# A change to a kernel

A Trainium2 kernel in raw Bass. Each change is traced through the code before it is run; then its result is given, and at the end why.

## The inputs

From the reference program:

~~~python
D_MODEL = 1024
BATCH = 1
SEQ = 256
DEPTH = 2
D_MIX = D_MODEL
HEAD_DIM = 64
A_HEADS = 4
A_WIDTH = A_HEADS * HEAD_DIM
A_CHUNK = 128
B_HEADS = 8
B_DK = 64
B_DV = 64
B_WIDTH = B_HEADS * B_DV
B_CONV = 4
B_CHUNK = 64
C_HEADS = 4
C_DK = 32
C_DV = 64
C_KEY = C_HEADS * C_DK
C_WIDTH = C_HEADS * C_DV
C_RANK = 16
C_TAU = 16.0
C_CHUNK = 64
D_FF = 2816
ALPHA = (2.0 * DEPTH) ** 0.25
BETA_INIT = (8.0 * DEPTH) ** -0.25
EPS = 1e-5
SPLITS = (A_WIDTH, A_WIDTH,
          3 * B_WIDTH, B_WIDTH, B_HEADS, B_HEADS,
          C_KEY, C_KEY, C_WIDTH, C_WIDTH, C_RANK)
D_IN = sum(SPLITS)
DEPTH_2 = 1
MIX_WIDTH = D_MODEL
A_WIDTH_2 = MIX_WIDTH // 2
B_WIDTH_2 = MIX_WIDTH - A_WIDTH_2
A_HEADS_2 = A_WIDTH_2 // HEAD_DIM
B_HEADS_2 = B_WIDTH_2 // (2 * HEAD_DIM)
DIL_PATTERNS = ((128, 1), (512, 4), (2048, 16))
BAND_BLOCK = 128
Q_BLOCK = 128
N_EXPERTS = 32
TOP_K = 4
D_FF_2 = D_MODEL
SWIGLU_LIMIT = 7.0
SWIGLU_ALPHA = 1.702
MOE_BLOCK = 128
RMS_EPS = 1e-6
def setup_inputs(seed=0):
    out = dict(first_inputs(seed))
    for name, value in second_inputs(seed + 1).items():
        if name != "x":
            out[name + "_2"] = value
    return out
def setup_inputs(seed=0):
    import zlib
    import numpy as np
    out = dict(_drawn_inputs(seed))
    spreads = {}
    factors = {'sgu_ln_g': 5.6,
     'sgu_ln_b': 8.0,
     'gla_gate_up': 2.705,
     'gla_gate_b': 5.015,
     'gla_norm_g': 2.787,
     'norm1_g_2': 3.433,
     'a_q_norm_g_2': 8.0,
     'a_k_norm_g_2': 8.0,
     'b_q_norm_g_2': 6.852,
     'b_k_norm_g_2': 6.672,
     'lambda_q1_2': 62.232,
     'lambda_k1_2': 200.0,
     'lambda_q2_2': 3.185,
     'diff_norm_g_2': 4.298,
     'b_router_2': 17.279,
     'b_gate_up_2': 38.856,
     'b_down_2': 48.944,
     'norm2_g_2': 2.814}
    for name, (base, spread) in spreads.items():
        noise = np.random.default_rng([zlib.crc32(name.encode()), seed]).standard_normal(out[name].shape)
        drawn = base * np.exp(spread * noise) if base else spread * noise
        out[name] = jnp.asarray(drawn.astype(out[name].dtype))
    for name, factor in factors.items():
        out[name] = (out[name] * factor).astype(out[name].dtype)
    return out
~~~

## The kernel

This version passes the check below. Parts that the changes do not touch are left out, as marked.

~~~python
import math
from contextlib import ExitStack
import concourse.bass as bass
from concourse import mybir
F32 = mybir.dt.float32
ALU = mybir.AluOpType
ACT = mybir.ActivationFunctionType
AX = mybir.AxisListType.X
P = 128
RING = 6
GROUPS = ((8, 4), (18, 4))
EXTRA = sum(n for _, n in GROUPS)
SLOT = 2048
# ... lines 14 to 31 left out
        self.engine, self.sem, self.n = engine, sem, 0
# ... lines 33 to 50 left out
class Chip:
    def __init__(self, nc, D, T):
# ... lines 53 to 59 left out
        self.psum = nc.alloc_psum_tensor("banks", [P, 8, 512], F32)
        w = Words(self.memory, 0, words)
        self.ident = w.take(P)
# ... lines 63 to 96 left out
    def issue(self, sp, loads, lo, hi):
        for n in range(lo, min(hi, len(loads))):
            if n >= RING:
                sp.wait_ge(self.used, n - RING + 1)
            src = loads[n]
# ... lines 102 to 110 stand in the diff
ADA_BLOCK, ADA_ROWS, ADA_FIRST = 1536, 8, 2
def ffn_order(steps):
    order = [("gu", 0, 0), ("gu", 0, 1), ("gu", 1, 0), ("gu", 1, 1), ("y", 0)]
    for ft in range(steps):
# ... lines 115 to 131 left out
def take_over(chip, s, sp, rows, mod):
# ... lines 133 to 137 left out
    for i, v in enumerate((g, b)):
        sp.dma_start(chip.norm_gb[:, i, :], v[l:l + 1, :].to_broadcast([P, chip.D])).then_inc(s["norm_gb"], 16)
# ... lines 140 to 144 left out
    for tt in range(chip.NT):
# ... lines 146 to 150 left out
def post_norm(chip, s, gamma_beta, y_done, skip, eps, free_bank, between):
# ... lines 152 to 159 left out
    def vector(dve, chain):
# ... lines 161 to 177 left out
        def last_blocks(tt, lo=4, hi=8):
            dve.wait_ge(s["x_turned"], 2 * tt + 2)
            for k in range(lo, hi):
                m = nc.vector.tensor_scalar(chip.xT[:, k, tt * P:tt * P + P], chip.psum[:, 2 * tt + 1, (k % 4) * P:(k % 4) * P + P],
                                            gbT[:, 0, k:k + 1], gbT[:, 1, k:k + 1], ALU.mult, ALU.add)
            if hi == 8:
                m.then_inc(s["xT_new"], 1)
# ... lines 185 to 192 left out
        last_blocks(0, 4, 6)
# ... lines 194 to 197 left out
        last_blocks(0, 6, 8)
        last_blocks(1)
    def tensor(pe):
        for tt in range(2):
            if tt:
                between(pe)
            for h in range(2):
# ... lines 205 to 208 left out
                for k in range(4 * h, 4 * h + 4):
                    m = nc.tensor.transpose(chip.psum[:, 2 * tt + h, (k % 4) * P:(k % 4) * P + P],
                                            x[:, tt, k * P:k * P + P], chip.ident)
                m.then_inc(s["x_turned"], 1)
        fill(chip, free_bank, 3)
# ... lines 214 to 239 left out
def ffn_phase(chip, s, spent, l, loads, base, F, FT, gamma_beta, skip, room, b_ada, rows_before, mod_before, on_gpsimd=None, columns=()):
    nc, D, KD, NT = chip.nc, chip.D, chip.KD, chip.NT
    STEPS, C = F // FT, FT // P
    gate, hidden = (chip.tmp[:, i, :].rearrange("p (t n) -> p t n", t=NT)[:, :, 0:FT] for i in range(2))
    w = Words(room, 0, room.shape[1])
    pairs = w.take(2 * 4 * SLOT).rearrange("p (b s q n) -> p b s q n", b=2, s=2, q=2)
    down_rows = w.take(2 * 2 * SLOT).rearrange("p (b s n) -> p b s n", b=2, s=2)
# ... lines 247 to 249 left out
    psum = chip.psum
# ... lines 251 to 258 left out
    def split_place(i):
# ... lines 260 to 262 left out
        return [down_rows[:, ft % 2, part, :] for part in range(2)]
# ... lines 264 to 277 left out
    with nc.Block() as block:
# ... lines 279 to 295 left out
        def _(pe):
# ... lines 297 to 306 left out
            def gate_up(ft, tt):
                if tt == 0:
                    pe.wait_ge(chip.used, base + load_gu(ft) + 2)
                pe.wait_ge(s["hidden"], NT * (ft - 1) + tt + 1)
# ... lines 311 to 318 left out
            def turn(ft):
                pe.wait_ge(s["hidden"], NT * ft + NT)
                if ft >= 2:
                    pe.wait_ge(s["hidden_low"], ft - 1)
                for tt in range(NT):
                    for c in range(C):
                        j = tt * C + c
                        m = nc.tensor.transpose(psum[:, TURN + ft % 2, j * P:j * P + P],
                                                hidden[:, tt, c * P:c * P + P], chip.ident)
                m.then_inc(s["turned"], 1)
            def product(ft, tt, c, hp, wp, h):
                rows = down_rows[:, ft % 2, wp, :].rearrange("p (c n) -> p c n", c=C)
# ... lines 331 to 379 left out
        def _(act):
# ... lines 381 to 383 left out
            def silu(ft, tt):
                act.wait_ge(s[f"gu{tt}"], ft + 1)
                if ft:
                    act.wait_ge(s["hidden"], NT * (ft - 1) + tt + 1)
# ... lines 388 to 411 left out
        def _(dve):
# ... lines 413 to 426 left out
            def product(ft, tt):
# ... lines 428 to 430 left out
                tt_op(hidden[:, tt, :], gate[:, tt, :], psum[:, GU + tt, FT:2 * FT], ALU.mult)\
                    .then_inc(s["hidden"], 1)
# ... lines 433 to 460 left out
FFN = "columns acc_zero acc_bias mod_row mod_stored pchain gu0 gu1 x_lead lead hidden hidden_lead hidden_low turned gate down chain " + POST_NORM
def masks(chip, pool, chain):
# ... lines 463 to 467 left out
    for m, cols in ((chip.chunk.rearrange("p (c n) -> p c n", c=2), 64), (chip.chunk_ones, P)):
        chain(keep_where(out=m, in_=m, compare_op=ALU.is_ge, fill=0.0, base=0,
                         pattern=[[-64, 2], [0, cols]], channel_multiplier=1))
        chain(keep_where(out=m, in_=m, compare_op=ALU.is_ge, fill=0.0, base=63,
                         pattern=[[64, 2], [0, cols]], channel_multiplier=-1))
    chain(nc.gpsimd.tensor_copy(chip.chunk_col, chip.chunk[:, 0:P:64]))
    chain(keep_where(out=chip.incl, in_=chip.chunk, compare_op=ALU.is_ge, fill=0.0, base=0,
                     pattern=[[1, P]], channel_multiplier=-1))
    chain(keep_where(out=chip.later, in_=chip.chunk, compare_op=ALU.is_gt, fill=0.0, base=0,
# ... lines 477 to 482 left out
    own_half(chip.ident64, chip.ident)
# ... lines 484 to 486 left out
    for q in range(6):
# ... lines 488 to 492 left out
        chain(keep_where(out=m, in_=m, compare_op=ALU.is_ge, fill=0.0, base=0,
                         pattern=[[-2 * half, P // (2 * half)], [0, half]], channel_multiplier=1))
        chain(keep_where(out=m, in_=m, compare_op=ALU.is_ge, fill=0.0, base=half - 1,
# ... lines 496 to 499 left out
    chain(keep_where(out=m, in_=m, compare_op=ALU.is_ge, fill=0.0, base=0,
                     pattern=[[-32, 4], [0, 64]], channel_multiplier=1))
    chain(keep_where(out=m, in_=m, compare_op=ALU.is_ge, fill=0.0, base=31,
                     pattern=[[32, 4], [0, 64]], channel_multiplier=-1))
def constants(chip, s, x_in, c_in, loads):
    nc, NT = chip.nc, chip.NT
    c_rows = chip.norm_gb[0:8, 0, 0:P]
    with nc.Block() as block:
        @block.gpsimd
        def _(pool):
            chain = Chain(pool, s["chain"])
            keep_where = nc.gpsimd.affine_select
            chain(nc.gpsimd.memset(chip.ident, 0.0))
            keep_where(out=chip.ident, in_=chip.ident, compare_op=ALU.not_equal, fill=1.0, base=0,
                       pattern=[[-1, P]], channel_multiplier=1).then_inc(s["ident"], 1)
# ... lines 515 to 525 left out
        def _(pe):
            pe.wait_ge(s["x"], 16)
            pe.wait_ge(s["ident"], 1)
            for tt in range(NT):
                for k in range(chip.KD):
                    m = nc.tensor.transpose(chip.psum[:, 2 * tt + k // 4, (k % 4) * P:(k % 4) * P + P],
                                            chip.x[:, tt, k * P:k * P + P], chip.ident)
# ... lines 533 to 535 left out
            nc.tensor.transpose(chip.psum[:, 4, 0:8], c_rows, chip.ident[0:8, 0:8]).then_inc(s["turned"], 1)
# ... lines 537 to 551 left out
def each_col(v, n):
    return v.unsqueeze(2).to_broadcast([v.shape[0], v.shape[1], n])
def each_block(v, a):
    return v.unsqueeze(1).to_broadcast([v.shape[0], a, v.shape[1]])
# ... lines 556 to 568 left out
MIX = ("mod_row mod_stored chain pchain small par_turned par sgu_wT zeros unit evac conv silu back tok "
# ... lines 570 to 582 left out
def mix_phase(chip, s, spent, l, loads, base, par, gamma_beta, skip, room, rows_before, mod_before):
    nc, D, KD, NT = chip.nc, chip.D, chip.KD, chip.NT
    psum, ident = chip.psum, chip.ident
# ... lines 586 to 621 left out
    S = w.take(512).rearrange("p (b g v) -> p b g v", b=2, g=4)
# ... lines 623 to 647 left out
    with nc.Block() as block:
# ... lines 649 to 692 left out
        def _(pe):
# ... lines 694 to 717 left out
            def back(t, bank):
                pe.wait_ge(s["silu"], t + 1)
                for tt in range(NT):
# ... lines 721 to 728 left out
                    m.then_inc(s["back"], 1)
# ... lines 730 to 747 left out
            def cumulate():
                pe.wait_ge(s["lg"], 1)
                for tt in range(NT):
                    bank = psum[:, 7 - tt, :]
# ... lines 752 to 1113 left out
        def _(dve):
            chain = Chain(dve, s["chain"])
            tt_op, ts, stt, cp = nc.vector.tensor_tensor, nc.vector.tensor_scalar, nc.vector.scalar_tensor_tensor, nc.vector.tensor_copy
# ... lines 1117 to 1136 left out
            def take_back(t, bank):
                for n in (2 * t, 2 * t + 1):
                    dve.wait_ge(s["back"], n + 1)
                    cp(qkv[:, n % 2, 512 * t:512 * t + 512], psum[:, bank + n % 2, :]).then_inc(s["tok"], 1)
# ... lines 1141 to 1178 left out
            def gated(tt):
# ... lines 1180 to 1215 left out
            ts(lg[:, :, 8:136], lg[:, :, 8:136], -1 / 16, None, ALU.mult).then_inc(s["lg"], 1)
# ... lines 1217 to 1255 left out
            chain(ts(q_rn, q_rn, 64 ** -0.5, None, ALU.mult))
# ... lines 1257 to 1323 left out
            for n in range(2 * NT):
# ... lines 1325 to 1341 left out
                elif n == 2:
                    gated(0)
            squares(1)
            gated(1)
# ... lines 1346 to 1357 left out
class Routed:
    def __init__(self, chip, w):
        self.x = chip.x
        self.gates = w.take(chip.NT * NE).rearrange("p (t e) -> p t e", t=chip.NT)
# ... lines 1362 to 1364 left out
        self.gainT, self.shiftT, self.scaleT = (w.take(chip.KD) for _ in range(3))
# ... lines 1366 to 1391 left out
def add_x(chip, tt, h):
    chip.nc.tensor.matmul(chip.psum[:, ACC + 2 * tt + h, :], chip.ident, chip.x[:, tt, h * 512:h * 512 + 512], start=True, stop=True,
# ... lines 1394 to 1402 left out
class AttendRoom:
    def __init__(self, chip, parts, later, words, routed):
# ... lines 1405 to 1411 left out
        self.gatesT = w.take(chip.T)
# ... lines 1413 to 1429 left out
        self.ones, self.before = w.take(P), w.take(P)
# ... lines 1431 to 1445 left out
def attend_phase(chip, s, spent, routed, room, par, loads, base, n_project, b_down, mod_row, w_gate_up, b_gate_up, w_down, rows_before):
    nc, D, KD, NT = chip.nc, chip.D, chip.KD, chip.NT
    psum, ident = chip.psum, chip.ident
# ... lines 1449 to 1470 left out
    with nc.Block() as block:
        @block.sync
        def _(sp):
            row = lambda v: v[0:1, :].to_broadcast([P, v.shape[1]])
            column = lambda v: v.rearrange("a (k p) -> p (a k)", p=P)
            small = [(room.dg, row(diff_g)), (room.br, row(b_router)),
                     (room.wr, w_router[0:1, :, :].rearrange("a (k p) e -> p (a k) e", p=P)),
                     (routed.gate2, mod_row[0:1, 5 * D:6 * D].to_broadcast([P, D]))]
# ... lines 1479 to 1484 left out
            thin += [(dst.rearrange("p (j c) -> p j c", c=2), by_pair(src)) for dst, src in
                     ((routed.gainT, norm2[0:1, :]), (routed.scaleT, mod_row[0:1, 4 * D:5 * D]),
                      (routed.shiftT, mod_row[0:1, 3 * D:4 * D]))]
# ... lines 1488 to 1495 left out
            sp.dma_start(room.gate1, mod_row[0:1, 2 * D:3 * D].to_broadcast([P, D])).then_inc(s["gate1"], 16)
# ... lines 1497 to 1524 left out
        def _(pool):
            chain = Chain(pool, s["pchain"])
            sel = nc.gpsimd.affine_select
# ... lines 1528 to 1535 left out
            chain(sel(out=room.count[:, P:2 * P], in_=room.count[:, P:2 * P], compare_op=ALU.is_ge, fill=0.0, base=0,
                      pattern=[[1, P]], channel_multiplier=-1))
            pool.wait_ge(s["count"], 1)
            for m, fill in ((room.count, 0.0), (room.far, FAR)):
                for a, n, start in ((0, P, 0), (P, 2 * P, P)):
                    chain(sel(out=m[:, a:a + n], in_=m[:, a:a + n], compare_op=ALU.is_ge, fill=fill, base=start,
# ... lines 1542 to 1547 left out
            chain(sel(out=room.before, in_=room.before, compare_op=ALU.is_gt, fill=0.0, base=0,
# ... lines 1549 to 1553 left out
            for i in range(P // NE):
                chain(nc.gpsimd.memset(chip.bias_halves[i * NE:i * NE + NE, CAP * (i % 2):CAP * (i % 2) + CAP], 1.0))
# ... lines 1556 to 1558 left out
        def _(pe):
            mm = nc.tensor.matmul
            def row_sums():
                fill(chip, 3, 5)
# ... lines 1563 to 1589 left out
            def turn_heads(n):
# ... lines 1591 to 1593 left out
                bank = (4, 6, 0, 2)[n]
                for tt in range(NT):
                    for g in range(4):
                        m = nc.tensor.transpose(psum[:, bank + tt, g * P:g * P + P], heads(n)[:, tt, g * P:g * P + P], ident)
# ... lines 1598 to 1613 left out
            def turn_w(n):
# ... lines 1615 to 1618 left out
                for c in range(2 if n < STEPS else 1):
                    for b in range(3):
                        m = nc.tensor.transpose(psum[:, pair(n) + c, b * P:b * P + P], t_buf[:, n % 2, c, b * P:b * P + P], ident)
# ... lines 1622 to 1634 left out
            def turn_a():
                pe.wait_ge(s["o"], STEPS)
                for tt in range(NT):
                    for i in range(STEPS):
                        m = nc.tensor.transpose(psum[:, 4 + tt, i * P:i * P + P], o_rows(i)[:, tt, :], ident)
                m.then_inc(s["mix_turned"], 1)
            def turn_b(i):
# ... lines 1642 to 1645 left out
                for tt in range(NT):
                    m = nc.tensor.transpose(psum[:, pair(STEPS + i) + 1, tt * P:tt * P + P], o_rows(STEPS + i)[:, tt, :], ident)
# ... lines 1648 to 1663 left out
            fill(chip, 3, 8)
# ... lines 1665 to 1727 left out
            def turn_x(tt, h):
                pe.wait_ge(s["x_new"], 1 if tt == 0 else 2 + h)
                for k in range(4 * h, 4 * h + 4):
                    m = nc.tensor.transpose(psum[:, 4 + 2 * tt + h, (k % 4) * P:(k % 4) * P + P],
                                            chip.x[:, tt, k * P:k * P + P], ident)
# ... lines 1733 to 1744 left out
            turn_x(1, 1)
            logits(0, 0)
            logits(0, 1)
            logits(1, 0)
# ... lines 1749 to 1754 stand in the diff
            mm(psum[:, 5, NE:2 * NE], room.before, routed.chosen[:, 1, 0:NE], start=True, stop=False)
            mm(psum[:, 5, NE:2 * NE], room.ones, routed.chosen[:, 0, 0:NE], start=False, stop=True)\
                .then_inc(s["route_mm"], 1)
# ... lines 1758 to 1764 stand in the diff
            def lead(u):
                if u % 2 == 0:
                    chip.arrived(act, base + u // 2)
                if u >= 4:
# ... lines 1769 to 1774 left out
            def evac(t):
                act.wait_ge(s["split_used"], 4 * t + 4)
                bank = 2 * (t % 2)
                copy(proj[:, :, 512 * t:512 * t + 512], psum[:, bank:bank + 2, :]).then_inc(s["evac"], 1)
# ... lines 1779 to 1786 left out
            def take_keys(kind):
                act.wait_ge(s["heads_turned"], 2 * kind + 2)
                bank = (6, 2)[kind]
                copy(kT[kind].rearrange("p g (t n) -> p t g n", t=NT),
                     psum[:, bank:bank + 2, :].rearrange("p t (g n) -> p t g n", g=4)).then_inc(s["k_T"], 1)
# ... lines 1792 to 1918 left out
            for tt in range(NT):
                m = func(routed.gates[:, tt, :], room.logit[:, tt, 0:NE], ACT.Exp, bias=st[:, 10 + tt:11 + tt])
# ... lines 1921 to 1924 left out
        def _(dve):
            chain = Chain(dve, s["chain"])
            tt_op, ts, stt, cp = nc.vector.tensor_tensor, nc.vector.tensor_scalar, nc.vector.scalar_tensor_tensor, nc.vector.tensor_copy
# ... lines 1928 to 1943 left out
            def count_hits(bits):
                chain(ts(room.dmask, room.distance, bits, None, ALU.bitwise_and))
                chain(ts(room.hit, room.dmask, 0, None, ALU.is_equal))
# ... lines 1947 to 1951 left out
            def small_ones():
# ... lines 1953 to 1957 left out
                stt(routed.gainT, routed.scaleT, 1.0, routed.gainT, ALU.add, ALU.mult)
                chain(ts(room.dg, room.dg, 1.0 - LAMBDA_INIT, None, ALU.mult))
            def router_shift():
                chain(ts(room.cst, room.wr[:, 0, :], shift2T[:, 0:1], None, ALU.mult))
# ... lines 1962 to 1966 left out
            def finish_count():
                dve.wait_ge(s["ln_out"], 1)
                chain(ts(room.count, room.count, 0.0, FAR, ALU.is_equal, ALU.mult))
# ... lines 1970 to 1972 left out
                chain(ts(st[:, 24:25], st[:, 24:25], LAMBDA_INIT, None, ALU.subtract))
# ... lines 1974 to 1985 left out
            def take_queries(kind):
                dve.wait_ge(s["heads_turned"], 2 * kind + 1)
                bank = (4, 0)[kind]
                for tt in range(NT):
                    m = ts(qT[kind][:, :, tt * P:tt * P + P], psum[:, bank + tt, :].rearrange("p (g n) -> p g n", g=4),
                           room.gains[:, 2 * kind:2 * kind + 1], None, ALU.mult)
                m.then_inc(s["q_T"], 1)
            def soft(n):
# ... lines 1994 to 2008 left out
                ts(peak(n), peak(n), -ATT_SCALE, None, ALU.mult).then_inc(s["t_max"], 1)
            def weigh(n):
# ... lines 2011 to 2013 left out
                chain(ts(part[:, 2:4], part[:, 2:4], st[:, 24:25], None, ALU.mult))
                for tt, (a, b) in enumerate(PIECES):
                    m = ts(e[:, 0, a:b], e[:, 0, a:b], part[:, tt:tt + 1], None, ALU.mult)
# ... lines 2017 to 2079 left out
            ts(room.hit, room.count, 1.0, None, ALU.max).then_inc(s["ln_in"], 1)
# ... lines 2081 to 2140 left out
            def last_blocks(tt):
                dve.wait_ge(s["x_turned"], 2 * tt + 2)
                for k in range(4, 8):
                    m = ts(chip.xT[:, k, tt * P:tt * P + P], psum[:, 5 + 2 * tt, (k - 4) * P:(k - 3) * P],
# ... lines 2145 to 2153 stand in the diff
            logit = room.logit
            for tt in range(NT):
                m = stt(logit[:, tt, 0:NE], psum[:, 4, tt * NE:tt * NE + NE], st[:, 4 + tt:5 + tt], room.cst, ALU.mult, ALU.add)
            chain(m)
# ... lines 2158 to 2161 left out
            ts(st[:, 10:10 + NT], hst[:, 0:16:8], -1.0, None, ALU.mult)
# ... lines 2163 to 2167 left out
            ts(routed.chosen[:, :, 0:NE], room.marked[:, :, 0:NE], MARK, None, ALU.is_equal).then_inc(s["rank"], 1)
            dve.wait_ge(s["rank"], 1)
            tt_op(routed.scaled[:, :, 0:NE], routed.chosen[:, :, 0:NE], each_col(st[:, 4:4 + NT], NE), ALU.mult)
            dve.wait_ge(s["route_mm"], 1)
            cp(routed.place[:, :, 0:NE], psum[:, 5, 0:2 * NE].rearrange("p (t e) -> p t e", t=NT))
            dve.wait_ge(s["r_exp"], 1)
ROUTED_WORDS = 3450 + 72
# ... lines 2175 to 2181 stand in the diff
        eng.wait_ge(sem, value)
def first_experts_loads(w_gate_up):
    return [gate_up_rows(w_gate_up, 0, k).unsqueeze(1) for k in range(RING)]
D_EXPERT = 1024
HALF = D_EXPERT // 2
EXPERT_WORDS = 2 * CAP + 256 + 256 + 3 * HALF + 2 * 8 * CAP + HALF + 3
LATE_WORDS = 2048 + 256 + 256 + 1 + 4 * 1024 + 256 + NE + 1 + 6 * SLOT + 2 * P
class ExpertRoom:
    def __init__(self, chip, words, attend):
# ... lines 2191 to 2195 left out
        self.sel = take3(chip.NT, CAP)
        self.back = take3(chip.NT, P)
        self.scatterT = take3(chip.NT, P)
        self.gate, self.up, self.sig = (wide.take(HALF) for _ in range(3))
        self.xeT, self.actT = take3(8, CAP), take3(8, CAP)
        self.ye = self.xe = wide.take(HALF)
class LateRoom:
    def __init__(self, chip, words):
        w = Words(words, 0, words.shape[1])
        self.bias_row, self.bias = w.take(2048), chip.norm_gb.rearrange("p s d -> p (s d)")
        self.sel = w.take(256).rearrange("p (t n) -> p t n", t=2)
        self.idle = w.take(1)
        self.sig = w.take(1024)
# ... lines 2209 to 2222 left out
def experts_phase(chip, s, spent, base, routed, room, gatesT, b_down_rows, b_down, w_gate_up, b_gate_up, w_down, out):
    nc, D, KD, NT = chip.nc, chip.D, chip.KD, chip.NT
    psum, ident = chip.psum, chip.ident
    G8, D4 = KD, KD // 2
    LAST = NE - 1
    first_turn = lambda e: isinstance(e, int) and e == 0
    outside = lambda e: isinstance(e, int) and e == -1
    CYCLE = 2 * RING
    assert LOADS == CYCLE and CYCLE - G8 == D4
    def number(e, j):
        return j if first_turn(e) else G8 + LOADS * (e - 1) + j
    def taken(e, j):
        return base + j if first_turn(e) else e * LOADS + (base + j - D4)
# ... lines 2236 to 2302 left out
    def rows_in(e):
        return room.actT if first_turn(e) else room.xeT
    def act_rows(e):
        return room.xeT if isinstance(e, int) and e == LAST else room.actT
    halves = [slice(CAP * h, CAP * h + CAP) for h in range(2)]
    with nc.Block() as block:
        @block.sync
        def _(sp):
            down_rows = lambda e, k: down_pair(w_down, e, k)
# ... lines 2312 to 2318 left out
            def turn(e):
                if isinstance(e, int) and e == LAST:
                    for k in range(G8):
                        load(LAST, k, gate_up_rows(w_gate_up, LAST, k))
                    for k in range(D4):
                        load(LAST, G8 + k, down_rows(LAST - 1, k))
# ... lines 2325 to 2327 left out
                else:
                    j0 = D4 // 2 if e == 1 else 0
# ... lines 2330 to 2334 left out
            sp.dma_start(b_down_rows[0:NE, :], b_down[0:1, :, :].rearrange("a e n -> (a e) n")).then_inc(s["down_rows"], 16)
# ... lines 2336 to 2347 left out
            for k in range(D4 - 1):
                load(NE, k, down_rows(LAST, k))
            sp.wait_ge(chip.used, emptied(NE, D4 - 1))
            for c, sem in enumerate((full(NE, D4 - 1), s["last_half"])):
                part = slice(c * D_EXPERT, c * D_EXPERT + D_EXPERT)
                sp.dma_start(slot(NE, D4 - 1)[:, part], down_rows(LAST, D4 - 1)[:, part]).then_inc(sem, 16)
# ... lines 2354 to 2356 left out
            store(chip, sp, routed, out, 1, chip.stored)
        @block.gpsimd
        def _(pool):
            pool.sem_clear(spent)
        @block.tensor
# ... lines 2362 to 2370 stand in the diff
                    for g, bank in enumerate((GATE_BANK, UP_BANK)):
                        mm(psum[:, bank, :], room.pick, room.bias[:, g, :],
# ... lines 2373 to 2378 stand in the diff
                            m = mm(psum[halves[h], bank, :], rows_in(e)[:, k, :],
                                   rows[:, c0 + h * HALF:c0 + h * HALF + HALF], start=False, stop=True,
                                   skip_group_check=True)
                    m.then_inc(chip.used, 1)
                    if k == 3 and between:
# ... lines 2384 to 2389 stand in the diff
                    reach(pe, s["ye"], e - 1 if bank == Y_BANK else 0)
                for i in tiles:
                    pe.wait_ge(*landed(e, j0 + i))
                    tile = slot(e, j0 + i)
                    for c in range(2):
# ... lines 2395 to 2397 left out
                        for h in range(2):
                            m = mm(psum[halves[h], bank, :], act_rows(e - 1)[:, k, :], block_of(tile, c, h),
                                   start=(k == 0), stop=(k == KD - 1))
                    m.then_inc(chip.used, 1)
            def in_halves(e, i):
                return isinstance(e, int) and e == NE and i == D4 - 1
            def turn_back(e):
                pe.wait_ge(s["back"], e)
                pe.wait_ge(s["act"], e)
                for tt in range(NT):
# ... lines 2408 to 2415 stand in the diff
                m.then_inc(s["gathered"], 1)
            def turn_rows(e):
                pe.wait_ge(s["rows_out"], e + 2)
                reach(pe, s["back_out"], e)
                if first_turn(e):
                    pe.wait_ge(s["gatesT"], 1)
                for c in range(4):
                    bank = Y_BANK if outside(e) and c >= 2 else SHARED_BANK
                    m = nc.tensor.transpose(psum[:, bank, c * P:c * P + P], room.xe[:, c * P:c * P + P], ident)
# ... lines 2425 to 2430 stand in the diff
                gather(e)
            def turn_gates():
                pe.wait_ge(s["gates"], 1)
                for tt in range(NT):
                    m = nc.tensor.transpose(psum[0:NE, SHARED_BANK, tt * P:tt * P + P], routed.gates[:, tt, :], ident)
                m.then_inc(s["tables_turned"], 1)
            def turn_hidden(e):
                pe.wait_ge(s["hidden"], e + 1)
                if isinstance(e, int) and e == LAST:
                    pe.wait_ge(s["back_out"], LAST)
                else:
                    pe.wait_ge(s["xe"], e + 2)
                for c in range(4):
                    m = nc.tensor.transpose(psum[:, SHARED_BANK, c * P:c * P + P],
                                            room.sig[:, c * P:c * P + P], ident)
                m.then_inc(s["turned"], 1)
            def scatter(e):
                pe.wait_ge(s["ye"], e)
                pe.wait_ge(s["back_out"], e)
# ... lines 2450 to 2456 left out
            def add_bias():
                pe.wait_ge(s["down_bias"], 1)
                for tt in range(NT):
                    for h in range(2):
                        c = slice(h * 512, h * 512 + 512)
                        mm(psum[:, ACC + 2 * tt + h, :], gatesT[0:NE, tt * P:tt * P + P], b_down_rows[0:NE, c],
                           start=False, stop=True, skip_group_check=True)
            def turn(e):
                gate_up(e, range(AHEAD if isinstance(e, int) and e == 1 else 0, G8), lambda: middle(e))
                turn_rows(e)
# ... lines 2467 to 2472 stand in the diff
            add_x(chip, 1, 0)
            gate_up(0, range(G8), lambda: middle(0), lambda: turn_rows(0))
            add_x(chip, 1, 1)
            fill(chip, Y_BANK, 1)
# ... lines 2477 to 2501 left out
        def _(act):
            copy = nc.scalar.copy
            def take_back(e):
                act.wait_ge(s["back_turned"], e)
                reach(act, s["scat"], e - 1)
                copy(room.scatterT.rearrange("p t n -> p (t n)"), psum[:, SHARED_BANK, 0:NT * P])\
                    .then_inc(s["back_out"], 1)
            def take_rows(e):
                act.wait_ge(s["gathered"], e + 2)
                for c in range(2):
                    m = copy(room.xe.rearrange("p (j c n) -> p c j n", j=2, c=2)[:, c, :, :],
                             psum[:, Y_BANK, :].rearrange("p (j n c) -> p c j n", j=2, c=2)[:, c, :, :])
# ... lines 2514 to 2524 stand in the diff
                nc.scalar.activation(room.sig, room.gate, ACT.Sigmoid, scale=1.702).then_inc(s["sig"], 1)
            def take_hidden(e):
                act.wait_ge(s["turned"], e + 1)
                copy(act_rows(e).rearrange("p (h c) n -> p c h n", h=2),
# ... lines 2529 to 2550 left out
        def _(dve):
            tt_op, ts, stt = nc.vector.tensor_tensor, nc.vector.tensor_scalar, nc.vector.scalar_tensor_tensor
            def select(e):
                reach(dve, s["gathered"], e + 1)
# ... lines 2555 to 2569 stand in the diff
                chain(tt_op(routed.gates, routed.gates, routed.chosen[:, :, 0:NE], ALU.mult))
                chain(nc.vector.tensor_reduce(st[:, 40:42], routed.gates, AX, ALU.add))
                chain(nc.vector.reciprocal(st[:, 40:42], st[:, 40:42]))
                tt_op(routed.gates, routed.gates, each_col(st[:, 40:42], NE), ALU.mult).then_inc(s["gates"], 1)
                dve.wait_ge(s["gates"], 1)
                dve.wait_ge(s["tables_turned"], 1)
                nc.vector.tensor_copy(gatesT[0:NE, :], psum[0:NE, SHARED_BANK, 0:chip.T]).then_inc(s["gatesT"], 1)
            def select_back(e):
                reach(dve, s["back_turned"], e - 1)
                for tt in range(NT):
                    m = ts(room.back[:, tt, :].rearrange("p (h n) -> p h n", h=2),
                           each_block(routed.iota[:, 0:CAP], 2), routed.place[:, tt, ds1(e - 1)],
                           routed.gates[:, tt, ds1(e - 1)], ALU.is_equal, ALU.mult)
                m.then_inc(s["back"], 1)
            def pick(e):
                ts(room.pick, room.halves, room.rows[:, ds1(e)], None, ALU.mult).then_inc(s["picked"], 1)
            def activate(e):
                dve.wait_ge(chip.used, taken(e, G8))
                reach(dve, s["turned"], e)
                ts(room.gate, psum[:, GATE_BANK, :], 7.0, None, ALU.min).then_inc(s["g_ready"], 1)
                ts(room.up, psum[:, UP_BANK, :], 7.0, -7.0, ALU.min, ALU.max).then_inc(s["gu_read"], 1)
                if not (isinstance(e, int) and e == LAST):
                    pick(e + 1)
                dve.wait_ge(s["gu_read"], e + 1)
                dve.wait_ge(s["sig"], e + 1)
                tt_op(room.gate, room.gate, room.sig, ALU.mult).then_inc(s["gated"], 1)
                dve.wait_ge(s["gated"], e + 1)
                by_row = lambda v: v.rearrange("p (n c) -> p c n", c=4)
                stt(room.sig.rearrange("p (c n) -> p c n", c=4), by_row(room.up), 1.0, by_row(room.gate),
                    ALU.add, ALU.mult).then_inc(s["hidden"], 1)
            def take_down(e, done, bank=Y_BANK):
                dve.wait_ge(chip.used, done)
                reach(dve, s["scat"], e - 1)
                tt_op(room.ye, psum[:, bank, :], gate2, ALU.mult).then_inc(s["ye"], 1)
            def tables():
                dve.wait_ge(s["down_rows"], 16)
# ... lines 2606 to 2627 left out
            take_down(NE, taken(NE, D4), GATE_BANK)
# ... lines 2629 to 2634 left out
def late_round(chip, s, routed, room, w_gate_up, b_gate_up, w_down, e, half, gate2_row, out):
    nc, D, KD, NT = chip.nc, chip.D, chip.KD, chip.NT
    psum, ident, rows = chip.psum, chip.ident, room.rows
    flat = lambda b, n: psum[:, b:b + n, :].rearrange("p b n -> p (b n)")
    columns = lambda x, k: x.rearrange("p (j n c) -> p j c n", j=KD // 2, c=2)[:, k // 2, k % 2, :]
    with nc.Block() as block:
        @block.sync
        def _(sp):
            sp.wait_ge(chip.stored, 16 * NT)
            sp.dma_start(routed.gate2, gate2_row.to_broadcast([P, D])).then_inc(s["l_gate"], 16)
# ... lines 2645 to 2661 left out
        def _(pe):
# ... lines 2663 to 2670 left out
            for tt in range(NT):
                m = nc.tensor.transpose(psum[:, 5, tt * P:tt * P + P], room.sel[:, tt, :], ident)
# ... lines 2673 to 2681 left out
            for k in range(KD):
                m = nc.tensor.transpose(psum[:, 6 + k // 4, (k % 4) * P:(k % 4) * P + P],
                                        room.gate[:, k * P:k * P + P], ident)
# ... lines 2685 to 2700 left out
        def _(act):
            copy = nc.scalar.copy
            act.wait_ge(s["l_gathered"], 1)
            for k in range(KD):
                m = nc.scalar.activation(room.xeT[:, k, :], psum[:, 6 + k // 4, (k % 4) * P:(k % 4) * P + P], ACT.Identity,
                                         bias=routed.shiftT[:, k:k + 1], scale=routed.gainT[:, k:k + 1])
# ... lines 2707 to 2710 left out
            nc.scalar.activation(room.sig, room.gate, ACT.Sigmoid, scale=1.702).then_inc(s["l_sig"], 1)
# ... lines 2712 to 2718 left out
        def _(dve):
            tt_op, ts, stt = nc.vector.tensor_tensor, nc.vector.tensor_scalar, nc.vector.scalar_tensor_tensor
            chain = Chain(dve, s["chain"])
            for i in range(2):
                chain(ts(room.places[:, i, :], routed.iota, float(CAP + i * P), None, ALU.add))
            for tt in range(NT):
                ts(room.rows_of_e[:, tt, :], room.places[:, ds1(half), :].rearrange("p a n -> p (a n)"), routed.place[:, tt, ds1(e)],
                   routed.scaled[:, tt, ds1(e)], ALU.is_equal, ALU.mult)
                m = ts(room.sel[:, tt, :], room.places[:, ds1(half), :].rearrange("p a n -> p (a n)"), routed.place[:, tt, ds1(e)],
# ... lines 2728 to 2734 left out
            ts(room.gate, room.gate, 7.0, None, ALU.min).then_inc(s["l_capped"], 1)
            ts(room.up, room.up, 7.0, -7.0, ALU.min, ALU.max)
            dve.wait_ge(s["l_sig"], 1)
            tt_op(room.gate, room.gate, room.sig, ALU.mult).then_inc(s["l_gated"], 1)
# ... lines 2739 to 2742 left out
            for tt in range(NT):
                acc = routed.acc[:, tt, :]
                chain(stt(room.up, flat(2 + 2 * tt, 2), routed.gates[:, tt, ds1(e)], routed.gate2, ALU.mult, ALU.mult))
                tt_op(acc, acc, room.up, ALU.add).then_inc(s["l_added"], 1)
                dve.wait_ge(s["l_added"], tt + 1)
def late_experts(chip, s, routed, room, w_gate_up, b_gate_up, w_down, gate2_row, out):
    nc = chip.nc
    longest = nc.values_load(routed.longest[0:1, 0:1], min_val=0, max_val=chip.T)
    with nc.If(longest > CAP):
        with nc.Fori(0, NE) as e:
            length = nc.values_load(routed.lengths[0:1, ds1(e)], min_val=0, max_val=chip.T)
            with nc.If(length > CAP):
# ... lines 2755 to 2761 left out
def second_half(chip, s_attend, s_first, s_late, routed, par, loads, base, n_project, mod_row, w_gate_up, b_gate_up, w_down, b_down, out, rows_before):
    nc = chip.nc
    with nc.sbuf_tensor("attend_words", [P, ATTEND_WORDS], F32) as words:
        with nc.sbuf_tensor("attend_parts", [P, PARTS_WORDS], F32R) as parts:
            pass
        with nc.sbuf_tensor("attend_later", [P, PARTS_WORDS], F32) as later:
            room = AttendRoom(chip, parts, later, words, routed)
            attend_phase(chip, s_attend, s_first.span(), routed, room, par, loads, base, n_project, b_down, mod_row, w_gate_up, b_gate_up, w_down, rows_before)
            experts_phase(chip, s_first, s_late.span(), base + n_project + N_OUT, routed, ExpertRoom(chip, words, room), room.gatesT, room.b_down, b_down,
                          w_gate_up, b_gate_up, w_down, out)
# ... lines 2772 to 2778 stand in the diff
b_ada_2 norm1_g_2 w_in_2 a_q_norm_g_2 a_k_norm_g_2 b_q_norm_g_2 b_k_norm_g_2 lambda_q1_2 lambda_k1_2 lambda_q2_2
lambda_k2_2 diff_norm_g_2 w_out_2 norm2_g_2 w_router_2 b_router_2 w_gate_up_2 b_gate_up_2 w_down_2 b_down_2""".split()
def build(nc, a, out):
    DEPTH, D, F = a["ffn1_w1"].shape
    T = a["x"].shape[1]
    alpha = (2.0 * DEPTH) ** 0.25
    chip = Chip(nc, D, T)
    wide, slim = semaphores(nc, "wide", WIDE_SET), semaphores(nc, "slim", SLIM_SET)
# ... lines 2787 to 2821 left out
    routed = Routed(chip, Words(kept, 0, ROUTED_WORDS))
# ... lines 2823 to 2826 left out
    second_half(chip, Sems(wide, ATTEND), Sems(slim, EXPERTS), Sems(wide, LATE), routed, att_par, loads, base[-1],
# ... lines 2828 to 2843 left out
~~~

## The check

Each version is built for the chip and then run in the instruction-level simulator with its race detector on. The run must end, and the outputs must be finite and agree with the reference within bounds. A version can fail by a data race, a semaphore race, a deadlock, NaN or inf, wrong values, a read of memory that it has not written, or a refusal by the build. The simulator fills memory that was never written with NaN and refuses most reads of bytes that still belong to an earlier tile. The race detector takes semaphore waits and drains, with what follows from them, as order. Queue order serves between TensorE's matmuls and transposes, except in the row-tile case below; on another engine it does not order a compute instruction's write after an earlier compute instruction's read, whatever the distance. It also counts as data races, when nothing orders them, two engines on one PSUM bank and 32-partition quadrant, reads included; two matmuls from different row tiles of one tiling mode into one bank and quadrant; and two Pool instructions in which different Q7 cores both read or both write the same 16 partitions, the cores being counted from each operand's start partition. A wait on an engine's compute instruction covers its earlier compute instructions. Most reads of SBUF or PSUM bytes last written under another tensor's name are refused, padding included.

## Change 1, to the kernel above

~~~diff
--- before.py
+++ after.py
@@ -102,9 +102,9 @@
             dst = self.ring[:, self.slot(n), 0:src.shape[1] * src.shape[2]]
             sp.dma_start(dst.rearrange("p (a b) -> p a b", a=src.shape[1]), src)\
               .then_inc(self.full[self.slot(n)], 16)
-def fill(chip, bank, n):
+def fill(chip, bank, n, blocks=2):
     for _ in range(n):
-        chip.nc.tensor.matmul(chip.psum[:, bank, 0:2 * P], chip.ident, chip.ident.unsqueeze(1).to_broadcast([P, 2, P]),
+        chip.nc.tensor.matmul(chip.psum[:, bank, 0:blocks * P], chip.ident, chip.ident.unsqueeze(1).to_broadcast([P, blocks, P]),
                               start=True, stop=True)
 def rows_of(w, l, r0, nrow, c0, c1):
     return w[ds1(l), r0:r0 + nrow * P, c0:c1].rearrange("a (k p) n -> p (a k) n", p=P)
@@ -1749,6 +1749,7 @@
             logits(1, 1).then_inc(s["r_mm"], 1)
             add_x(chip, 0, 0)
             fill(chip, 3, 1)
+            fill(chip, 3, 1, 1)
             pe.wait_ge(s["rank"], 1)
             pe.wait_ge(s["pchain"], POOL_ALL)
             mm(psum[:, 5, 0:NE], room.before, routed.chosen[:, 0, 0:NE], start=True, stop=True)
@@ -1758,7 +1759,7 @@
             mm(psum[:, 6, 0:NE], room.ones, routed.chosen[:, 0, 0:NE], start=True, stop=False)
             mm(psum[:, 6, 0:NE], room.ones, routed.chosen[:, 1, 0:NE], start=False, stop=True)\
                 .then_inc(s["count_mm"], 1)
-            fill(chip, 3, 1)
+            fill(chip, 3, 1, 1)
         @block.scalar
         def _(act):
             copy, func = nc.scalar.copy, nc.scalar.activation
@@ -2145,9 +2146,9 @@
                            gain2T[:, k:k + 1], None, ALU.mult)
                 m.then_inc(s["hT_last"], 1)
             last_blocks(0)
+            last_blocks(1)
             dve.wait_ge(s["cst_mm"], 1)
             chain(tt_op(room.cst, psum[:, 1, 0:NE], room.br, ALU.add))
-            last_blocks(1)
             dve.wait_ge(s["n_rms"], 1)
             chain(recip(st[:, 4:6], st[:, 2:4]))
             dve.wait_ge(s["r_mm"], 1)
@@ -2175,7 +2176,7 @@
 LOADS = 12
 CAP = 64
 ACC, GATE_BANK, UP_BANK, Y_BANK, SHARED_BANK = 0, 4, 5, 6, 7
-EXPERTS = ("gates tables_turned gatesT down_rows xe_low chain picked gu_read g_ready sig gated hidden sel back back_turned back_out gathered rows_out rows_turned xe "
+EXPERTS = ("gates tables_turned gatesT down_rows xe_low xe_first sel_first chain picked gu_read g_ready sig gated hidden sel back back_turned back_out gathered rows_out rows_turned xe "
            "turned act ye scat last_half down_bias tables scat_first first_rows last_rows")
 def reach(eng, sem, value):
     if not isinstance(value, int) or value > 0:
@@ -2362,9 +2363,8 @@
         def _(pe):
             mm = nc.tensor.matmul
             def gate_up(e, tiles, between=None, later=None):
-                pe.wait_ge(s["xe"], e + 1)
-                if first_turn(e):
-                    pe.wait_ge(s["xe_low"], 1)
+                if not first_turn(e):
+                    pe.wait_ge(s["xe"], e + 1)
                 reach(pe, s["gu_read"], e)
                 if tiles[0] == 0:
                     pe.wait_ge(s["picked"], e + 1)
@@ -2373,6 +2373,8 @@
                            start=True, stop=True)
                 for k in tiles:
                     pe.wait_ge(*landed(e, k))
+                    if first_turn(e):
+                        pe.wait_ge(*first_turned(k))
                     rows = slot(e, k)
                     for bank, c0 in ((GATE_BANK, 0), (UP_BANK, D_EXPERT)):
                         for h in range(2):
@@ -2384,6 +2386,10 @@
                         between()
                     if k == 5 and later:
                         later()
+            def first_turned(k):
+                if k % 4 >= 2:
+                    return s["xe_low"], 1 + k % 2 + 2 * (k // 4)
+                return (s["xe"], 1) if k == 5 else (s["xe_first"], 1 + k % 2 + 2 * (k // 4))
             def down(e, j0, tiles=range(D4), bank=Y_BANK):
                 if tiles[0] == 0:
                     pe.wait_ge(s["act"], e)
@@ -2408,8 +2414,11 @@
                     m = nc.tensor.transpose(psum[:, SHARED_BANK, tt * P:tt * P + P], room.back[:, tt, :], ident)
                 m.then_inc(s["back_turned"], 1)
             def gather(e):
-                pe.wait_ge(s["sel"], e + 2)
+                if not outside(e):
+                    pe.wait_ge(s["sel"], e + 2)
                 for tt in range(NT):
+                    if outside(e):
+                        pe.wait_ge(*((s["sel_first"], 1) if tt == 0 else (s["sel"], 1)))
                     for h in range(2):
                         m = mm(psum[halves[h], Y_BANK, :], room.sel[:, tt, :], routed.x[:, tt, h * HALF:h * HALF + HALF],
                                start=(tt == 0), stop=(tt == NT - 1))
@@ -2425,6 +2434,8 @@
                 m.then_inc(s["rows_turned"], 1)
             def middle(e):
                 if first_turn(e):
+                    pe.wait_ge(s["xe"], 1)
+                    pe.wait_ge(s["xe_low"], D4)
                     turn_gates()
                 else:
                     turn_back(e)
@@ -2467,6 +2478,7 @@
                 down(e, G8)
                 turn_hidden(e)
                 scatter(e)
+            fill(chip, Y_BANK, 1)
             gather(-1)
             add_x(chip, 0, 1)
             turn_rows(-1)
@@ -2514,11 +2526,13 @@
                 m.then_inc(s["rows_out"], 1)
             def take_gathered(e):
                 act.wait_ge(s["rows_turned"], e + 2)
-                for c in range(2 if outside(e) else 4):
-                    for h in range(2):
+                for h in range(2):
+                    for c in range(2 if outside(e) else 4):
                         k = 4 * h + c
                         m = nc.scalar.activation(rows_in(e + 1)[:, k, :], psum[:, SHARED_BANK, c * P + CAP * h:c * P + CAP * h + CAP],
                                                  ACT.Identity, bias=routed.shiftT[:, k:k + 1], scale=routed.gainT[:, k:k + 1])
+                        if outside(e) and k < 5:
+                            m.then_inc(s["xe_first"], 1)
                 m.then_inc(s["xe"], 1)
             def sigmoid(e):
                 act.wait_ge(s["g_ready"], e + 1)
@@ -2555,15 +2569,16 @@
                 for tt in range(NT):
                     m = ts(room.sel[:, tt, :], routed.iota[:, 0:CAP], routed.place[:, tt, ds1(e + 1)],
                            routed.scaled[:, tt, ds1(e + 1)], ALU.is_equal, ALU.mult)
+                    if outside(e) and tt == 0:
+                        m.then_inc(s["sel_first"], 1)
                 m.then_inc(s["sel"], 1)
             def take_first_gathered():
                 dve.wait_ge(s["rows_turned"], 1)
-                for c in range(2, 4):
-                    for h in range(2):
+                for h in range(2):
+                    for c in range(2, 4):
                         k = 4 * h + c
-                        m = ts(rows_in(0)[:, k, :], psum[:, Y_BANK, c * P + CAP * h:c * P + CAP * h + CAP], routed.gainT[:, k:k + 1],
-                               routed.shiftT[:, k:k + 1], ALU.mult, ALU.add)
-                m.then_inc(s["xe_low"], 1)
+                        ts(rows_in(0)[:, k, :], psum[:, Y_BANK, c * P + CAP * h:c * P + CAP * h + CAP], routed.gainT[:, k:k + 1],
+                           routed.shiftT[:, k:k + 1], ALU.mult, ALU.add).then_inc(s["xe_low"], 1)
             def weights_of_tokens():
                 chain = Chain(dve, s["chain"])
                 st = chip.stats
@@ -2772,7 +2787,7 @@
     with nc.sbuf_tensor("late_room", [P, LATE_WORDS], F32) as words:
         late_experts(chip, s_late, routed, LateRoom(chip, words), w_gate_up, b_gate_up, w_down, mod_row[0:1, 5 * chip.D:6 * chip.D], out)
 FFN_STEP = 256
-WIDE_SET, SLIM_SET = 100, 30
+WIDE_SET, SLIM_SET = 100, 32
 START = "chain ident x c turned"
 INPUTS = """x ffn1_w1 ffn1_w3 ffn1_w2 ln1_g ln1_b w_in sgu_ln_g sgu_ln_b sgu_w sgu_b gdn_conv_w gdn_a_log gdn_dt_bias
 gdn_norm_g gla_gate_up gla_gate_b gla_norm_g w_out ln2_g ln2_b ffn2_w1 ffn2_w3 ffn2_w2 ln3_g ln3_b c_2 w_ada_2
~~~

### Trace

1. The hunks, in order.
 - `fill` gains `blocks=2`: output `psum[:, bank, 0:blocks*P]`, moving operand `[P, blocks, P]`.
 - Attend PE: one extra `fill(chip, 3, 1, 1)` before the `rank` wait. The final fill shrinks to one block. Bank 3.
 - Attend DVE: `last_blocks(1)` moves ahead of the `cst_mm` wait and the `room.cst` add. Banks 7 and 1.
 - `EXPERTS` gains `xe_first` and `sel_first`.
 - `gate_up`: the first turn drops its opening waits on `xe` and `xe_low` and waits per tile through `first_turned(k)`.
 - `gather(-1)`: waits `sel_first` 1, then `sel` 1. `middle(0)`: waits `xe` 1 and `xe_low` D4.
 - A new `fill(chip, Y_BANK, 1)` precedes `gather(-1)`. Bank 6.
 - `take_gathered` and `take_first_gathered` run h outside c, with more increments.
 - `select(-1)` increments `sel_first`. `SLIM_SET` goes from 30 to 32.

2. `fill` with one block. Output is `[P,128]` fp32, 512 bytes of bank 3. The moving operand is `ident` as `[P,1,P]`, 128 columns, and the stationary operand is unchanged. Both sides have 128 elements. Old callers get `blocks=2` and the old shapes. The output is at most one bank, in PSUM, written by TensorE, so the form is legal.

3. Does the extra bank 3 fill meet a reader? The line before it is already `fill(chip, 3, 1)`, with no wait between them, and the next PE line waits for `rank`. A reader that had to precede bank 3's reuse must already precede the first fill. No printed line between `add_x(chip, 0, 0)` and the phase's end reads bank 3. `add_x(chip, 1, 1)` later opens bank 3 with `start=True`, so the fill's data cannot enter the accumulator.

4. Attend DVE reorder. `last_blocks(1)` waits `x_turned` 4 and reads bank 5+2=7. Could `x_turned` 4 depend on the `cst` chain now behind it? PE's `turn_x(1, h)` waits `x_new` 2 and 3. Only the `cst` add stood between `last_blocks(0)` and `last_blocks(1)`, and it increments `chain`, not `x_new`. A producer of `x_new` on DVE is therefore already earlier. PE's middle lines (1733 to 1744) are left out, but a PE wait there on this one chain tick is nothing the printed lines suggest.
 The opposite direction: `cst_mm` used to be met before `last_blocks(1)` issued its `hT_last`, so it cannot need that increment. No cycle.

5. Is bank 1 overwritten before the later `cst` read? After the constant's matmul the PE writes are banks 6 and 7 (`turn_x(1, h)`), 4 (logits), 0 (`add_x(0,0)`), 3, 5 and 6. Bank 1 is next written by `add_x(chip, 0, 1)`, after `gather(-1)`, which waits `sel` 1 from DVE. A wait on DVE's instruction covers its earlier `cst` read. Closed.
 Same-engine hazards: `last_blocks(1)` writes `chip.xT` blocks 4 to 7 for tokens 128 to 255, which `last_blocks(0)` does not touch. The chain's number sequence is unchanged, since `last_blocks` takes no chain tick. `logit` reads `room.cst` after the chain waits.

6. Semaphore space. The old `EXPERTS` list counts to 24 at `scat`, then `last_half`, `down_bias`, `tables`, `scat_first`, `first_rows` and `last_rows` make 30. Two more make 32, equal to the new `SLIM_SET`. With 100 wide ones that is 132, plus the ring's six and 16 others. That is below the 256 on the core, of which some are reserved, so the room likely holds.

7. ACT's first turn, `take_gathered(-1)`: h=0 gives k=0,1; h=1 gives k=4,5. `k < 5` increments `xe_first` to 1, 2, 3 for k=0,1,4; k=5 leaves the loop as `m` and increments `xe` to 1.
 `first_turned`: k=0 gives 1, k=1 gives 1+1=2, k=4 gives 1+0+2=3, k=5 gives `xe` 1. All four match. For other e, h=0 runs k=0..3 and h=1 runs k=4..7, and the last still carries `xe`. Every k is written once.

8. DVE's `take_first_gathered`: k=2,3,6,7 raise `xe_low` to 1,2,3,4. `first_turned(2)` gives 1, (3) gives 2, (6) gives 1+0+2=3, (7) gives 1+1+2=4. They match. One engine raises each semaphore in order, so no wait can be met by a different increment. All final values are waited for: `xe_first` 3 at k=4, `xe_low` 4 in `middle(0)`, `xe` 1 there, `sel_first` 1 in `gather`.

9. Banks during the early `gate_up(0)`. It writes banks 4 and 5 while ACT reads `SHARED_BANK` 7 and DVE reads `Y_BANK` 6, which are different banks. Do older reads of 4 and 5 remain? DVE read logits from bank 4 and `place` from bank 5 before `select(-1)`, and PE waited `sel` 1 in `gather(-1)`. Closed. The bias matmul waits `picked` 1 for `room.pick`.

10. After k=3, `between` runs `middle(0)`. Its first write is `turn_gates` into bank 7, which ACT may still read for k=4,5: `pe.wait_ge(s["xe"], 1)` covers that. `gather(0)` then writes bank 6, which DVE reads for k=6,7: `pe.wait_ge(s["xe_low"], D4)` with D4 = KD//2 = 4 covers that, as does the wait for `gates` in `turn_gates`. After k=5, `turn_rows(0)` writes bank 7 behind both waits. Nothing PE writes before `middle` touches 6 or 7: tiles 0 to 3 use 4 and 5, and `add_x(1,0)` uses bank 2.

11. Deadlock at `middle(0)`? `xe` 1 and `xe_low` 4 need only `rows_turned` 1, incremented by `turn_rows(-1)` before `gate_up(0)`. The old code needed both conditions even earlier, so neither producer depends on a later PE instruction.

12. `gather(-1)`: tt=0 waits `sel_first` 1, incremented on the write of `room.sel[:, 0, :]`; tt=1 waits `sel` 1, incremented on the write of `room.sel[:, 1, :]`. Matmuls start at tt=0 and stop at tt=1 in bank 6 on partitions 0-63 and 64-127, with nothing between on PE but a wait. The `start` of half 0 clears quadrants 0 and 1 only, and half 1 clears 2 and 3. `select(0)` reuses `sel` behind `gathered` 1. For loop values of e, `outside(e)` is false and the old wait stays.

13. The new `fill(chip, Y_BANK, 1)` has no wait. What could still read bank 6? The `count_mm` result `psum[:, 6, 0:NE]` is the candidate. `count_mm` is not among the names in `EXPERTS`, so its reader belongs to the attend block; printed DVE code there ends with the `r_exp` wait and never reads bank 6. The reader stands in left-out lines, most plausibly ACT's after the exponentials.
 Is it ordered before PE's next-block fill? `pool.sem_clear(spent)` at the start of the experts block resets the attend phase's semaphores and would be unsafe without a join of all engines between the two blocks. Apart from such a join, the waits of `gather(-1)` reach ACT only through `r_exp`, which DVE had waited for, and not a read after it. That join is what the fill rests on. The join is only inferred here, so this stays the weakest point.

14. Does the fill's data leak? `gather(-1)` uses `start=(tt == 0)` over all 512 columns and 128 partitions, overwriting it. Between the fill and these matmuls, all from one row tile, queue order serves. `chip.ident` was written long before.

15. Buffers under new timing: `rows_in(0)` is `room.actT`, written by ACT and DVE in disjoint k and read by PE only behind the per-tile wait. ACT's next write of `room.xe` waits `gathered` 2, issued after `turn_rows(-1)` on PE. No name or allocation moves, so no stale bytes appear.

16. Weighing. The counts in steps 7 and 8 match for all eight tiles, and banks 6 and 7 are protected by the two waits in `middle(0)`. The riskiest new access is the unguarded fill of bank 6, closed by the join between blocks that `pool.sem_clear(spent)` presupposes, with its reader out of sight. The forecast is a pass; if it failed, a race on bank 6 would be the form.

Verdict before the run: it passes the check (chance of passing: 85 in 100).

### Result

The version passed the check. It also gave the right result on a Trainium2 chip.

## Why change 1 passed

A near version failed with a data race:

~~~text
PsumBankConflict: PSUM bank conflict (core 0): PE WRITE(banks) and the earlier Activation READ(banks) both use PSUM bank 7, partitions 0-31, and nothing orders them: the earlier instruction is Activation instruction #600 and engine PE is only synchronized with Activation instructions through #598.
Prior Instruction I-12420 : ACT Activation out=[dt.float32@memory_set+5243:[[22380, 128], [1, 64]]] in=[dt.float32@banks_set+3776:[[4096, 128], [1, 64]], dt.float32@kept_set+275:[[3522, 128], [1, 1]], dt.float32@kept_set+267:[[3522, 128], [1, 1]], 0] func=ActivationFunctionType.Identity  update:S[slim21]++1
[cut]
~~~

From that version to this one:

~~~diff
--- before.py
+++ after.py
@@ -2435,4 +2435,6 @@
             def middle(e):
                 if first_turn(e):
+                    pe.wait_ge(s["xe"], 1)
+                    pe.wait_ge(s["xe_low"], D4)
                     turn_gates()
                 else:
~~~

The riskiest place is `middle(0)`, called after k == 3 of the first `gate_up`. By then PE has waited only for `xe_first` 2 (k=1) on ACT and `xe_low` 2 (k=3) on DVE. ACT may still be reading bank 7 for k=4 and 5, while `turn_gates` writes `psum[0:NE, SHARED_BANK, ...]`: bank 7, partitions 0-31. `pe.wait_ge(s["xe"], 1)` is met only by the k=5 activation and covers ACT's earlier ones.

The near version lacks that line, and its message fits. The read at `banks_set+3776` is 7·512 + 192, so c=1, h=1, k=5. It updates `slim21`, which is `xe`, counting `EXPERTS` from 0. ACT is at #600; PE is synchronized through #598, the k=1 activation if the four are consecutive. The message does not name the writing instruction; it is likely the first transpose of `turn_gates`. Before the change, the wait for `xe` opened `gate_up` and covered this.

The other added wait, `xe_low` D4 = 4, orders `gather(0)` behind DVE's bank 6 reads for k=6 and 7, but the wait for `gates` 1 in `turn_gates`, raised by a later DVE instruction, already does so. By the code, leaving out that wait alone would not race; that is not run.

The deciding rule, that two engines on one bank and quadrant need an order, reads included, is in the message and in the Trainium skill's PSUM page, which reports a hardware error for it. The near version's chip behaviour is not run.

The trace in hindsight. The forecast was right. Step 10 decided it: `turn_gates` into bank 7 against ACT's k=4,5, matched with its wait in `middle(0)`; `gather(0)` into bank 6 against DVE's k=6,7 was matched with its wait too, though the wait for `gates` already orders it. Steps 7 and 8 supply the counts behind it, and recounting gives the same values; step 6's 30 and 32 names also hold. Step 13 rested on left-out lines and a guess: the bank 6 reader ("most plausibly ACT's") is not printed, and the join between blocks was inferred from `pool.sem_clear(spent)`. Step 16 ranked that fill as riskiest, while the near version broke at bank 7. The pass shows no conflict on bank 6 in the simulator, without showing which line orders it. Step 4 also left the middle PE lines open; the run ended, so no deadlock arose there.

To carry over. When one opening wait is split into per-tile waits, list every PSUM bank written part-way through the loop, and check that PE has waited for the last reader of that bank, not merely for the tiles consumed so far.
